# A change to a kernel

A Trainium2 kernel in raw Bass. Each change is traced through the code before it is run; then its result is given, and at the end why.

## The inputs

From the reference program:

~~~python
D_MODEL = 1024
BATCH = 1
SEQ = 1024
DEPTH = 1
HEAD_DIM = 64
GDN_HEADS = 6
GDN_DIM = GDN_HEADS * HEAD_DIM
GDN_CONV = 4
GDN_CHUNK = 64
NSA_HEADS = 6
NSA_KV_HEADS = 2
NSA_GROUP = NSA_HEADS // NSA_KV_HEADS
NSA_DIM = NSA_HEADS * HEAD_DIM
NSA_KV_DIM = NSA_KV_HEADS * HEAD_DIM
CMP_STRIDE = 16
CMP_LEN = 2 * CMP_STRIDE
SEL_BLOCK = 64
SEL_TOPK = 8
WINDOW = 512
Q_BLOCK = 128
CONV_CH = 256
CONV_WIDTH = 31
MIX_DIM = GDN_DIM + NSA_DIM + CONV_CH
D_FF = 2816
FFN_CONV = 3
ROPE_THETA = 10000.0
EPS = 1e-6
NEG = -1e30
FORCE = 1e4
SPLIT_SIZES = (GDN_DIM, GDN_DIM, GDN_DIM, GDN_DIM, GDN_HEADS, GDN_HEADS,
               NSA_DIM, NSA_KV_DIM, NSA_KV_DIM, NSA_KV_DIM, NSA_KV_DIM, NSA_KV_DIM, NSA_KV_DIM,
               3 * NSA_HEADS, 2 * CONV_CH)
IN_DIM = sum(SPLIT_SIZES)
kernel_name = "hybrid_gdn_nsa_conformer_block"
_drawn_inputs = setup_inputs
def setup_inputs(seed: int = 0) -> dict:
    key = jax.random.key(seed)
    ks = jax.random.split(key, 26)
    f32 = jnp.float32
    nrm = lambda k, shape, sc: jax.random.normal(k, shape, f32) * sc
    gain = lambda k, n: 1.0 + 0.05 * jax.random.normal(k, (DEPTH, n), f32)
    dt = jnp.exp(jax.random.uniform(ks[10], (DEPTH, GDN_HEADS), f32, math.log(1e-3), math.log(1e-1)))
    return {
        "x": jax.random.normal(ks[0], (BATCH, SEQ, D_MODEL), f32),
        "positions": (jnp.arange(SEQ, dtype=jnp.int32)[None, :]
                      + jax.random.randint(ks[1], (BATCH, 1), 0, SEQ, dtype=jnp.int32)),
        "norm_mix_pre": gain(ks[2], D_MODEL),
        "norm_mix_post": gain(ks[3], D_MODEL),
        "norm_ffn_pre": gain(ks[4], D_MODEL),
        "norm_ffn_post": gain(ks[5], D_MODEL),
        "w_in": nrm(ks[6], (DEPTH, D_MODEL, IN_DIM), D_MODEL ** -0.5),
        "w_out": nrm(ks[7], (DEPTH, MIX_DIM, D_MODEL), MIX_DIM ** -0.5),
        "gdn_conv_w": nrm(ks[8], (DEPTH, GDN_CONV, 3 * GDN_DIM), GDN_CONV ** -0.5),
        "gdn_a_log": jnp.log(jax.random.uniform(ks[9], (DEPTH, GDN_HEADS), f32, 1.0, 16.0)),
        "gdn_dt_bias": dt + jnp.log(-jnp.expm1(-dt)),
        "gdn_norm_g": gain(ks[11], HEAD_DIM),
        "nsa_cmp_wk": nrm(ks[12], (DEPTH, CMP_LEN, HEAD_DIM, HEAD_DIM), (CMP_LEN * HEAD_DIM) ** -0.5),
        "nsa_cmp_wv": nrm(ks[13], (DEPTH, CMP_LEN, HEAD_DIM, HEAD_DIM), (CMP_LEN * HEAD_DIM) ** -0.5),
        "nsa_cmp_pe_k": nrm(ks[14], (DEPTH, CMP_LEN, HEAD_DIM), 0.02),
        "nsa_cmp_pe_v": nrm(ks[15], (DEPTH, CMP_LEN, HEAD_DIM), 0.02),
        "cc_dw_w": nrm(ks[16], (DEPTH, CONV_WIDTH, CONV_CH), CONV_WIDTH ** -0.5),
        "cc_dw_b": nrm(ks[17], (DEPTH, CONV_CH), 0.02),
        "cc_ln_g": gain(ks[18], CONV_CH),
        "cc_ln_b": nrm(ks[19], (DEPTH, CONV_CH), 0.02),
        "ffn_w_up": nrm(ks[20], (DEPTH, D_MODEL, 2 * D_FF), D_MODEL ** -0.5),
        "ffn_conv_w": nrm(ks[21], (DEPTH, FFN_CONV, 2 * D_FF), FFN_CONV ** -0.5),
        "ffn_w_down": nrm(ks[22], (DEPTH, D_FF, D_MODEL), D_FF ** -0.5),
    }
def setup_inputs(seed=0):
    import zlib
    import numpy as np
    out = dict(_drawn_inputs(seed))
    spreads = {}
    factors = {'nsa_cmp_pe_k': 22.322, 'nsa_cmp_pe_v': 4.584, 'cc_dw_b': 3.027, 'cc_ln_b': 5.28}
    for name, (base, spread) in spreads.items():
        noise = np.random.default_rng([zlib.crc32(name.encode()), seed]).standard_normal(out[name].shape)
        drawn = base * np.exp(spread * noise) if base else spread * noise
        out[name] = __import__('jax').numpy.asarray(drawn.astype(out[name].dtype))
    for name, factor in factors.items():
        out[name] = (out[name] * factor).astype(out[name].dtype)
    return out
~~~

## The kernel

This version passes the check below. Parts that the changes do not touch are left out, as marked.

~~~python
import math
from contextlib import ExitStack
import numpy as np
import concourse.bass as bass
from concourse import mybir
F32 = mybir.dt.float32
BF16 = mybir.dt.bfloat16
I32 = mybir.dt.int32
ACT = mybir.ActivationFunctionType
ALU = mybir.AluOpType
AX = mybir.AxisListType
P = 128
S = 1024
D = 1024
NT = S // P
KD = D // P
HD = 64
GH = 6
GDIM = GH * HD
CH = 64
NH = 6
KV = 2
GRP = NH // KV
# ... lines 24 to 26 left out
SLC = 64
NSLC = S // SLC
TOPK = 8
# ... lines 30 to 38 left out
_W = (GDIM, GDIM, GDIM, GDIM, GH, GH, NH * HD, 128, 128, 128, 128, 128, 128, 3 * NH, 2 * CCH)
_O = [sum(_W[:i]) for i in range(len(_W) + 1)]
(C_GQ, C_GK, C_GV, C_GZ, C_GA, C_GB, C_NQ, C_NKC, C_NVC, C_NKS, C_NVS, C_NKW, C_NVW, C_NG, C_CU, IN_DIM) = _O
CM_BLOCKS = [(C_CU, 512), (C_GQ, 384), (C_GK, 384), (C_GV, 384), (C_NKC, 256)]
TM_BLOCKS = [(C_GZ, GDIM + 2 * GH), (C_NKS, 512), (C_NQ, NH * HD + 3 * NH)]
# ... lines 44 to 56 left out
def bc(ap, dim, n):
    v = ap.unsqueeze(dim)
    shape = list(v.shape)
    shape[dim] = n
    return v.broadcast_to(shape)
class Count:
    def __init__(self, sem):
        self.sem, self.n = sem, 0
# ... lines 65 to 77 left out
NCM = len(CM_BLOCKS)
def merge(*lists):
    tagged = [((i + 0.5) / len(l), n, s) for n, l in enumerate(lists) for i, s in enumerate(l)]
# ... lines 81 to 117 stand in the diff
    "wo_mm": ("cm_done", 15),
    "v_tp": ("h_tp", 8),
    "up_mm": ("tm_done", 24),
# ... lines 121 to 167 left out
def build(nc, a, out, scratch):
    ctx = ExitStack()
    with ctx:
        sem_names = {}
        def sem(name):
            if name not in sem_names:
                sem_names[name] = ctx.enter_context(nc.semaphore(name))
            return sem_names[name]
# ... lines 176 to 180 left out
        psum = ctx.enter_context(nc.psum_tensor("psum", [P, 8, 512], F32))
# ... lines 182 to 253 left out
        nmx, psums, coef = small([2]), small([2 * NH]), small([NH])
        pg = small([CH + 1])
        imp, rank = small([NSLC]), small([NSLC])
# ... lines 257 to 299 left out
        Tbd = mix1([GH, P])
        Xc, Tc, MIc = Drhs, qg, kb
# ... lines 302 to 315 left out
        oacc = mix2([NH, HD])
        otmp = mix2([NH, HD])
# ... lines 318 to 385 left out
        def conf_act(act):
# ... lines 387 to 393 left out
            act.wait_ge(sem("tm_done"), 3 * NT)
            act.activation(mix_hi[:, 6:8, :], cact, ACT.Copy).then_inc(sem("cc_hi"), 1)
        nsa_pt = [s for s in MIX if s[0] in ("Nq", "Nc2", "Nidx", "NT", "No")]
# ... lines 397 to 403 stand in the diff
        LO, HI = slice(0, CH), slice(CH, P)
        def mixer_loads(sp):
            sp.dma_start(dtb, a["gdn_dt_bias"][0].partition_broadcast(P)).then_inc(sem("gp_in"), 16)
            sp.dma_start(alog, a["gdn_a_log"][0].partition_broadcast(P)).then_inc(sem("gp_in"), 16)
            sp.wait_ge(sem("wc_zero"), 1)
            for w, dst, name in (("nsa_cmp_wk", wck, "wck_in"), ("nsa_cmp_wv", wcv, "wcv_in")):
                if dst is wcv:
                    sp.wait_ge(sem("wc_zero"), 2)
                for kv in range(KV):
                    r = slice(HD * kv, HD * kv + HD)
                    sp.dma_start(dst[r, :, HD * kv:HD * kv + HD], a[w][0].rearrange("l d e -> d l e")).then_inc(sem(name), 16)
            sp.wait_ge(sem("vc_out"), 4)
            for p, kv in ((0, 0), (1, 1), (2, 1)):
                sp.dma_start(vcbd[CH:CH + NCMP, p, HD:P], qn.rearrange("p h d -> p (h d)")[0:NCMP, P + HD * kv:P + HD * kv + HD])\
                    .then_inc(sem("vcbd_in"), 16)
        def mixer_pool(pool):
# ... lines 420 to 429 left out
            keep(tri, [[1, NSLC], [-1, NSLC]], 0, 0, 0.0, ALU.is_gt)
# ... lines 431 to 437 left out
            fill(blk_of[0:NSLC], 1.0)
# ... lines 439 to 494 left out
            pool.tensor_tensor(o[:, :, 1, :], s_[:, :, 0, :], c_[:, :, 1, :], ALU.add).then_inc(sem("kc_rot"), 1)
            pool.wait_ge(sem("kcT_out"), 1)
            pool.wait_ge(sem("vcbd_in"), 48)
            for m in (Sbd, kbTp, qTp, LTbd, Tbd, MIbd, QTbd[0], QTbd[1], qpad):
                pool.memset(m, 0.0).then_inc(sem("mix_zero"), 1)
            def scaled(dst, src, by, t):
                return pool.tensor_tensor(dst, src, bc(by[:, GH * t:GH * t + GH], 2, HD), ALU.mult)
            def A1b(t):
# ... lines 503 to 510 left out
            def A3a(t):
                if t:
                    pool.wait_ge(sem("g_uwm"), 2 * t)
                pool.tensor_tensor(Drhs, bc(Umask, 1, GH), bc(graw[:, GH * t:GH * t + GH], 2, CH), ALU.mult).then_inc(sem("g_drhs"), 1)
                pool.wait_ge(sem("g_DT"), t + 1)
                pool.tensor_tensor(DTs, DTc, bc(strict, 1, GH), ALU.mult).then_inc(sem("g_DTs"), 1)
            def A3b(t):
# ... lines 518 to 524 left out
            def C1(t):
                pool.wait_ge(sem("c_on"), t + 1)
                pool.tensor_tensor(on, on, zab[:, t, 0:GDIM].rearrange("p (h d) -> p h d", h=GH), ALU.mult).then_inc(sem("c_og"), 1)
            def C2(t):
                pool.wait_ge(sem("c_hi"), t + 1)
                tok = slice(t * P, (t + 1) * P)
                pool.tensor_tensor(mix_lo[:, 0:3, tok], mtmp, mix_hi[:, 0:3, tok], ALU.subtract).then_inc(sem("m_lo"), 1)
            def Nc1(t):
                if t == 0:
# ... lines 534 to 553 stand in the diff
            act.wait_ge(sem("gp_e"), 1)
            act.activation(stat_a, stat_a, ACT.Ln, bias=ones_c).then_inc(sem("gp_e"), 1)
            act.activation(alog, alog, ACT.Exp).then_inc(sem("gp_e"), 1)
            act.activation(stat_c, zab[:, :, GDIM + GH:], ACT.Exp, scale=-1.0).then_inc(sem("gp_e"), 1)
# ... lines 558 to 568 left out
            for p, kv in ((0, 0), (1, 0), (2, 1)):
                act.activation(vcbd[0:NCMP, p, 0:HD], vc[:, HD * kv:HD * kv + HD], ACT.Copy).then_inc(sem("vc_out"), 1)
            act.activation(flat(qn)[0:NCMP, P:2 * P], vc, ACT.Copy).then_inc(sem("vc_out"), 1)
            act.wait_ge(sem("kcT_mm"), 1)
            act.activation(kcT, psum[:, 2, 0:CH], ACT.Copy).then_inc(sem("kcT_out"), 1)
            def A1a(t):
                act.wait_ge(sem("g_qk"), t + 1)
                if t == 0:
                    act.wait_ge(sem("mix_zero"), 9)
                else:
# ... lines 579 to 584 stand in the diff
                act.activation(rs, rs, ACT.Exp, scale=-0.5).then_inc(sem("g_rs"), 1)
            def A2a(t):
                act.wait_ge(sem("g_t1"), 2 * t + 2)
                act.activation(kTn, psum[:, 1, 0:GDIM].rearrange("p (h c) -> p h c", h=3), ACT.Copy).then_inc(sem("g_kT"), 1)
            def A2b(t):
                act.wait_ge(sem("g_t2"), 2 * t + 2)
                ps = psum[:, 1, 0:GDIM].rearrange("p (h c) -> p h c", h=3)
                for par, rows in enumerate((LO, HI)):
                    act.activation(qTp[rows, :, par, :], ps[rows], ACT.Copy).then_inc(sem("g_qT"), 1)
# ... lines 594 to 603 stand in the diff
                act.wait_ge(sem("g_uwm"), 2 * t + 1)
                act.activation(flat(uu[t % 2]), psum[:, 0, 0:GDIM], ACT.Copy).then_inc(sem("g_uw"), 1)
                act.wait_ge(sem("g_uwm"), 2 * t + 2)
                act.activation(flat(nwT[t % 2]), psum[:, 1, 0:GDIM], ACT.Copy, scale=-1.0).then_inc(sem("g_uw"), 1)
# ... lines 608 to 613 stand in the diff
                act.activation(rs2, rs2, ACT.Exp, scale=-0.5).then_inc(sem("c_rs"), 1)
            def C2(t):
                act.wait_ge(sem("c_tp"), t + 1)
                tok = slice(t * P, (t + 1) * P)
                act.activation(flat(mtmp), psum[:, 2, 0:GDIM], ACT.Copy, scale=gng).then_inc(sem("c_m"), 1)
                act.wait_ge(sem("c_m"), t + 1)
                act.activation(mix_hi[:, 0:3, tok], mtmp, ACT.Copy).then_inc(sem("c_hi"), 1)
            def Nq(t):
                act.wait_ge(sem("n_ptm"), pt_use(("Nq", t)) + 1)
                ps = psum[:, 6, 0:GDIM].rearrange("p (g c) -> p g c", g=GRP)
                act.activation(qpad[LO, 0], ps[LO], ACT.Copy).then_inc(sem("n_q"), 1)
                act.activation(qpad[HI, 1], ps[HI], ACT.Copy).then_inc(sem("n_pt"), 1)
            def Nc1(t):
                act.wait_ge(sem("n_csc"), t + 1)
                act.activation(flat(csc), flat(csc), ACT.Exp).then_inc(sem("n_cex"), 1)
            def Nc2(t):
                u = pt_use(("Nc2", t))
                act.wait_ge(sem("n_ptm"), u + 1)
                act.activation(PTs[u % 2][:, 0:GDIM], psum[:, 6, 0:GDIM], ACT.Copy).then_inc(sem("n_pt"), 1)
            def Nidx(t):
                act.wait_ge(sem("n_ptm"), pt_use(("Nidx", t)) + 1)
                act.activation(selT[0:NSLC], psum[0:NSLC, 6, 0:2 * P].rearrange("p (k c) -> p k c", k=KV), ACT.Copy).then_inc(sem("n_pt"), 1)
            def Ns(t, kind, h):
                k0, k1 = key_blocks(t, kind)
                u = s_use(t, kind, h)
                n = (k1 - k0) * P
                act.wait_ge(sem("n_mx"), u + 1)
                act.activation(Pb[u % 2][:, 0:n], psum[:, 4:6, :].rearrange("p a b -> p (a b)")[:, 0:n], ACT.Exp,
                               bias=nmx[:, u % 2:u % 2 + 1], accum_out=psums[:, NH * kind + h:NH * kind + h + 1]).then_inc(sem("n_exp"), 1)
            def NT_(t, kind, h, n):
                u = pt_use(("NT", t, kind, h, n))
                b0, b1 = batches(t, kind)[n]
                act.wait_ge(sem("n_ptm"), u + 1)
                act.activation(PTs[u % 2][:, 0:(b1 - b0) * P], psum[:, 6, 0:(b1 - b0) * P], ACT.Copy).then_inc(sem("n_pt"), 1)
            def No(t):
                act.wait_ge(sem("n_ptm"), pt_use(("No", t)) + 1)
                tok = slice(t * P, (t + 1) * P)
# ... lines 651 to 657 stand in the diff
            own = Count(sem("dve_own2"))
            def then(ins):
                own.up(ins)
# ... lines 661 to 665 left out
            then(v.tensor_tensor(y3, zab[:, :, GDIM:GDIM + GH], bc(dtb, 1, NT), ALU.add))
            v.scalar_tensor_tensor(out=stat_b, in0=beta, scalar=-1.0, in1=beta, op0=ALU.mult, op1=ALU.max).then_inc(sem("gp_abs"), 1)
            v.wait_ge(sem("gp_e"), 5)
            then(v.scalar_tensor_tensor(out=graw, in0=beta, scalar=0.0, in1=stat_a, op0=ALU.max, op1=ALU.add))
            g3 = graw.rearrange("p (t h) -> p t h", h=GH)
            v.scalar_tensor_tensor(out=g3, in0=g3, scalar=-1.0, in1=bc(alog, 1, NT), op0=ALU.mult, op1=ALU.mult).then_inc(sem("graw"), 1)
            then(v.tensor_scalar(stat_c, stat_c, 1.0, None, ALU.add))
            then(v.reciprocal(beta.rearrange("p (t h) -> p t h", h=GH), stat_c))
            then(v.tensor_scalar(gate, gate, 1.0, None, ALU.add))
            then(v.reciprocal(gate, gate))
            v.wait_ge(sem("kc_mm"), 1)
            ps = psum[0:NCMP, 0, 0:P].rearrange("p (c d) -> p c d", d=32)
            for tab, dst in ((cos_t, vn), (sin_t, on)):
# ... lines 679 to 687 stand in the diff
                v.tensor_tensor(kn, psum[:, 1, 0:GDIM].rearrange("p (h d) -> p h d", h=GH), bc(rs[:, GH:], 2, HD), ALU.mult)\
                    .then_inc(sem("g_n"), 1)
            def A1b(t):
                v.wait_ge(sem("g_v"), t + 1)
                v.tensor_tensor(vb, psum[:, 0, 0:GDIM].rearrange("p (h d) -> p h d", h=GH),
                                bc(beta[:, GH * t:GH * t + GH], 2, HD), ALU.mult).then_inc(sem("g_vb"), 1)
            def A2a(t):
                v.wait_ge(sem("g_t1"), 2 * t + 2)
                ps = psum[:, 0, 0:GDIM].rearrange("p (h c) -> p h c", h=3)
                for par, rows in enumerate((LO, HI)):
                    v.tensor_copy(kbTp[rows, :, par, :], ps[rows]).then_inc(sem("g_kbT"), 1)
            def A2b(t):
                v.wait_ge(sem("g_t2"), 2 * t + 2)
                v.tensor_copy(flat(qgT[t % 2]), psum[:, 0, 0:GDIM]).then_inc(sem("g_qgT"), 1)
            def A3a(t):
                v.wait_ge(sem("g_DTs"), t + 1)
                v.wait_ge(sem("g_kk"), t + 1)
                then(v.tensor_tensor(flat(LTc), psum[:, 1, 0:GDIM], flat(DTs), ALU.mult))
# ... lines 706 to 708 left out
            def A3b(t):
# ... lines 710 to 712 left out
                v.tensor_tensor(flat(QTc), psum[:, 0, 0:GDIM], flat(DTc), ALU.mult).then_inc(sem("g_QTc"), 1)
            def M(t, l):
                v.wait_ge(sem("g_M"), LEVELS * t + l + 1)
                v.tensor_tensor(MIc, psum[:, 0, 0:GDIM].rearrange("p (h c) -> p h c", h=GH), bc(nm[:, l], 1, GH), ALU.mult)\
                    .then_inc(sem("g_MIc"), 1)
                v.wait_ge(sem("g_MIc"), LEVELS * t + l + 1)
                for rows in (LO, HI):
                    d_, s_ = bd(MIbd, MIc, rows)
                    v.tensor_copy(d_, s_).then_inc(sem("g_MI"), 1)
            def XT(t, l):
                v.wait_ge(sem("g_Tc"), LEVELS * t + l + 1)
                for rows in (LO, HI):
                    d_, s_ = bd(Tbd, Tc.rearrange("p h d -> p (h d)").rearrange("p (h c) -> p h c", h=GH), rows)
                    v.tensor_copy(d_, s_).then_inc(sem("g_Tbd"), 1)
            def B1(t, c):
# ... lines 728 to 730 left out
                v.tensor_tensor(flat(vn)[rows], psum[rows, 2, 0:GDIM], flat(uu[t % 2])[rows], ALU.add).then_inc(sem("b_vn"), 1)
                v.wait_ge(sem("b_o1"), n + 1)
                then(v.tensor_tensor(Sbd, Sbd, bc(EGL[:, t, c], 2, P), ALU.mult))
            def B2(t, c):
                n = 2 * t + c
                v.wait_ge(sem("b_dm"), n + 1)
# ... lines 737 to 745 stand in the diff
            heads = lambda ap: ap.rearrange("p (h d) -> p h d", h=NH)
            def Nc1(t):
                v.wait_ge(sem("n_cm"), t + 1)
                ps = heads(psum[:, 4, 0:GDIM])
                then(v.tensor_reduce(cmx, ps, AX.X, ALU.max))
# ... lines 751 to 780 stand in the diff
                        v.wait_ge(sem("n_ptm"), pt_use(("Nidx", t - 1)) + 1)
                    v.tensor_scalar(selb[:, kv], rank, float(TOPK), NEG, ALU.is_ge, ALU.mult).then_inc(sem("n_sel"), 1)
            def Ns(t, kind, h):
                k0, k1 = key_blocks(t, kind)
                u = s_use(t, kind, h)
                n = (k1 - k0) * P
                v.wait_ge(sem("n_sm"), u + 1)
                v.tensor_reduce(nmx[:, u % 2:u % 2 + 1], psum[:, 4:6, :].rearrange("p a b -> p (a b)")[:, 0:n], AX.X, ALU.max,
                                negate=True).then_inc(sem("n_mx"), 1)
            def Ne(t, kind):
# ... lines 791 to 804 stand in the diff
            pe.wait_ge(sem("tm_act"), 3 * NT)
            pe.wait_ge(sem("rot_mul"), 2 * NT)
            for i, m in enumerate((Ucum, SL, half_ones[0], half_ones[1])):
# ... lines 808 to 823 left out
            flat = lambda x: x.rearrange("p h d -> p (h d)")
            def A1a(t):
                if t:
                    pe.wait_ge(sem("g_uw"), 2 * t)
                tok = slice(t * P, (t + 1) * P)
                for i in range(2):
                    for p in range(3):
                        ins = pe.transpose(psum[:, i, p * P:(p + 1) * P], qkvT[:, 3 * i + p, tok], ident)
                ins.then_inc(sem("g_qk"), 1)
            def A1b(t):
# ... lines 834 to 838 left out
            def A2a(t):
                blocks(1, flat(kn), "g_t1")
                pe.wait_ge(sem("g_vb"), t + 1)
                pe.wait_ge(sem("g_kq"), 2 * t + 2)
                blocks(0, flat(kb), "g_t1")
            def A2b(t):
                pe.wait_ge(sem("g_kT"), t + 1)
                blocks(1, flat(qn), "g_t2")
                pe.wait_ge(sem("g_kbT"), 2 * t + 2)
                blocks(0, flat(qg), "g_t2")
# ... lines 849 to 854 left out
            def A3a(t):
                pe.wait_ge(sem("g_qgT"), t + 1)
                pe.wait_ge(sem("g_drhs"), t + 1)
                o = psum[:, 0, 0:GDIM].rearrange("p (h c) -> p h c", h=GH)
                pe.matmul(o, identb, bc(maskD, 1, GH), start=True, stop=True, skip_group_check=True)
# ... lines 860 to 862 left out
            def A3b(t):
                pe.wait_ge(sem("g_DT"), t + 1)
                products(0, qTp, "g_qk2")
            def M(t, l):
# ... lines 867 to 869 left out
                else:
                    pe.wait_ge(sem("g_Tc"), LEVELS * t + l)
                    if l >= 2:
                        pe.wait_ge(sem("g_X"), 4 * t + l - 1)
                o = psum[:, 0, 0:GDIM].rearrange("p (h c) -> p h c", h=GH)
                pe.matmul(o, identb, bc(negI, 1, GH), start=True, stop=True, skip_group_check=True)
                x = [Ic] * GH if l == 0 else [(MIc if l == 1 else Xc)[:, h] for h in range(GH)]
# ... lines 877 to 889 stand in the diff
                    r = Ic if l == 0 else tc_[:, h * CH:(h + 1) * CH]
                    ins = pe.matmul(psum[:, 0, h * CH:(h + 1) * CH], MIbd[:, h], r, start=True, stop=True)
                ins.then_inc(sem("g_Tm"), 1)
            def A4(t):
                pe.wait_ge(sem("g_Tbd"), 2 * LEVELS * (t + 1))
                pe.wait_ge(sem("g_kk2"), 2 * t + 2)
                for h in range(GH):
                    ins = pe.matmul(psum[:, 0, h * HD:(h + 1) * HD], Tbd[:, h], vb[:, h], start=True, stop=True)
                ins.then_inc(sem("g_uwm"), 1)
                for h in range(GH):
                    rows = (LO, HI)[h % 2]
                    ins = pe.matmul(psum[rows, 1, (h // 2) * P:(h // 2 + 1) * P], kbg[:, h], Tbd[:, h], start=True, stop=True)
                ins.then_inc(sem("g_uwm"), 1)
            def B1(t, c):
# ... lines 904 to 919 left out
            def B2(t, c):
                rows = (LO, HI)[c]
                pe.wait_ge(sem("b_vn"), 2 * t + c + 1)
                for p in range(3):
                    ins = pe.matmul(psum[:, 2, p * P:(p + 1) * P], flat(kdec[t % 2])[rows, p * P:(p + 1) * P],
                                    flat(vn)[rows, p * P:(p + 1) * P], start=True, stop=True)
                ins.then_inc(sem("b_dm"), 1)
            def B3(t):
# ... lines 928 to 932 left out
            def C2(t):
                pe.wait_ge(sem("c_og"), t + 1)
                pe.wait_ge(sem("b_S"), 4 * t + 4)
                blocks(2, flat(on), "c_tp")
            def pt_free(step):
                u = pt_use(step)
                if u:
                    pe.wait_ge(sem("n_pt"), u)
            def Nq(t):
                pt_free(("Nq", t))
                for g in range(GRP):
                    ins = pe.transpose(psum[:, 6, g * P:(g + 1) * P], qr[:, t, g].rearrange("p k d -> p (k d)"), ident)
                ins.then_inc(sem("n_ptm"), 1)
            def Nc1(t):
                pe.wait_ge(sem("n_pt"), pt_use(("Nq", t)) + 1)
                pe.wait_ge(sem("n_q"), t + 1)
                if t:
                    pe.wait_ge(sem("n_exp"), 2 * NH * t)
                else:
                    pe.wait_ge(sem("gp_exp"), 6)
                o = psum[:, 4, 0:GDIM].rearrange("p (h c) -> p h c", h=NH)
                pe.matmul(o, identb, bc(cmask[:, t], 1, NH), start=True, stop=True, skip_group_check=True)
                for h in range(NH):
                    ins = pe.matmul(o[:, h], qpad[:, h // GRP, h % GRP], kcT, start=False, stop=True, skip_group_check=True)
                ins.then_inc(sem("n_cm"), 1)
            def Nc2(t):
                pt_free(("Nc2", t))
# ... lines 960 to 962 left out
                ins.then_inc(sem("n_ptm"), 1)
            def o_free(n):
                t, k = divmod(n, 3)
                if k == 0 and t:
                    pe.wait_ge(sem("n_ot"), 2 * t)
                elif k == 1:
                    pe.wait_ge(sem("n_oc"), t + 1)
                elif k == 2:
                    pe.wait_ge(sem("n_ot"), 2 * t + 1)
            def Nc3(t):
                u = pt_use(("Nc2", t))
                pe.wait_ge(sem("n_pt"), u + 1)
                o_free(3 * t)
                for p in range(3):
                    ins = pe.matmul(psum[:, 7, p * P:(p + 1) * P], PTs[u % 2][:, p * P:(p + 1) * P], vcbd[:, p], start=True, stop=True)
                ins.then_inc(sem("n_om"), 1)
            def Nidx(t):
                pt_free(("Nidx", t))
                pe.wait_ge(sem("n_sel"), 2 * (t - 3))
                for kv in range(KV):
                    ins = pe.transpose(psum[0:NSLC, 6, kv * P:(kv + 1) * P], selb[:, kv], ident)
                ins.then_inc(sem("n_ptm"), 1)
            def Ns(t, kind, h):
                k0, k1 = key_blocks(t, kind)
                u = s_use(t, kind, h)
                kv, g = divmod(h, GRP)
                if u % (2 * NH):
# ... lines 990 to 992 left out
                if kind == 0 and h == 0 and t >= 4:
                    pe.wait_ge(sem("n_pt"), pt_use(("Nidx", t)) + 1)
                for c0 in range(k0, k1, 4):
                    c1 = min(c0 + 4, k1)
                    bank = 4 + (c0 - k0) // 4
                    o = psum[:, bank, 0:(c1 - c0) * P]
                    last = c1 == k1
                    sel = kind == 0 and t >= 4
                    far_c = kind == 1 and t >= WINDOW // P and c0 == k0
                    ins = pe.matmul(o, qpad[:, kv, g], kT2[:, kind, c0 * P:c1 * P], start=True, stop=True, skip_group_check=True)
                    if sel:
                        ins = pe.matmul(o, selT[0:NSLC, kv], blk_of[0:NSLC, c0 * P:c1 * P], start=False, stop=True,
# ... lines 1005 to 1010 left out
            def NT_(t, kind, h, n):
                step = ("NT", t, kind, h, n)
                pt_free(step)
                u = s_use(t, kind, h)
                pe.wait_ge(sem("n_exp"), u + 1)
                k0, _ = key_blocks(t, kind)
                b0, b1 = batches(t, kind)[n]
                for b in range(b0, b1):
                    ins = pe.transpose(psum[:, 6, (b - b0) * P:(b - b0 + 1) * P], Pb[u % 2][:, (b - k0) * P:(b - k0 + 1) * P], ident)
                ins.then_inc(sem("n_ptm"), 1)
            def NV(t, kind, h, n):
                u = pt_use(("NT", t, kind, h, n))
                pe.wait_ge(sem("n_pt"), u + 1)
                if h == 0 and n == 0:
                    o_free(3 * t + 1 + kind)
                k0, k1 = key_blocks(t, kind)
                b0, b1 = batches(t, kind)[n]
                kv = h // GRP
                for b in range(b0, b1):
                    ins = pe.matmul(psum[:, 7, h * HD:(h + 1) * HD], PTs[u % 2][:, (b - b0) * P:(b - b0 + 1) * P],
                                    vsw[:, b, kind, kv * HD:kv * HD + HD], start=(h == 0 and b == k0), stop=True,
                                    skip_group_check=True)
                if h == NH - 1 and b1 == k1:
                    ins.then_inc(sem("n_om"), 1)
            def No(t):
                pt_free(("No", t))
                pe.wait_ge(sem("n_acc"), 2 * t + 2)
# ... lines 1038 to 1044 stand in the diff
            for name, t in W_ORDER:
                steps[name](t)
        def wout_loads(sp):
            for c in range(KD):
                if c < 4:
                    sp.wait_ge(sem("m_lo"), NT)
                    sp.wait_ge(sem("mn_lo"), NT)
# ... lines 1052 to 1064 left out
        def wout_act(act):
            for c in range(KD):
                act.wait_ge(*late(f"wo_st{c % 4}", 16 * (c // 4 + 1)))
                act.activation(wo_hi[:, c], wo_st[c % 4], ACT.Copy).then_inc(late("wo_hi")[0], 1)
# ... lines 1069 to 1075 left out
            def W2(t):
# ... lines 1077 to 1083 left out
                act.activation(h2_hi[:, :, t * P:(t + 1) * P], hg2[t % 2], ACT.Copy).then_inc(late("v_hi")[0], 1)
            wrun(dict(W1=W1, W2=W2))
        def wout_pool(pool):
# ... lines 1087 to 1089 left out
            def W1(t):
                pool.wait_ge(*late("w_y", t + 1))
                pool.wait_ge(*late(f"xr_in{t % 2}", 16 * (t // 2 + 1)))
                pool.tensor_tensor(x1[t % 2], x1[t % 2], xr[t % 2], ALU.add).then_inc(late("x1")[0], 1)
# ... lines 1094 to 1120 left out
        def wout_pe(pe):
            pe.wait_ge(*late("wo_lo", KD))
            pe.wait_ge(sem("cc_lo"), 1)
            pe.wait_ge(sem("m_lo"), NT)
            pe.wait_ge(sem("mn_lo"), NT)
# ... lines 1126 to 1146 left out
        def up_loads(sp):
            sp.wait_ge(sem("mn_lo"), NT)
            sp.wait_ge(sem("m_lo"), NT)
# ... lines 1150 to 1155 left out
        def up_act(act):
            def split(i, s, after):
# ... lines 1158 to 1160 left out
                act.activation(up_hi[s], up_st[s], ACT.Copy).then_inc(late("up_hi")[0], 1)
            def body(i, more):
                for s in range(2):
# ... lines 1164 to 1166 left out
                    for g in range(2):
                        act.activation(y_up[s][:, g], up_ps[s][:, g], ACT.Copy, scale=wcol[s][:, 4 + g:5 + g]).then_inc(late("up_tap")[0], 1)
# ... lines 1169 to 1173 left out
                    act.activation(act_hi[:, bass.ds(j, 1)].rearrange('p o c -> p (o c)'), prod[s], ACT.Copy).then_inc(late("a_hi")[0], 1)
# ... lines 1175 to 1198 left out
        def up_dve(v):
            taps = pcol[:, PC_FCONV:PC_FCONV + 6 * NF].rearrange("p (l j) -> p l j", j=NF)
            def body(i, first):
                for s in range(2):
# ... lines 1203 to 1208 left out
                    for g in range(2):
                        ps = up_ps[s][:, g]
                        v.scalar_tensor_tensor(out=y_up[s][:, g, 1:S], in0=ps[:, 0:S - 1], scalar=wcol[s][:, 2 + g:3 + g],
                                               in1=y_up[s][:, g, 1:S], op0=ALU.mult, op1=ALU.add).then_inc(late("up_c1")[0], 1)
                        v.wait_ge(*late("up_c1", 2 * j + g + 1))
                        v.scalar_tensor_tensor(out=y_up[s][:, g, 2:S], in0=ps[:, 0:S - 2], scalar=wcol[s][:, g:g + 1],
                                               in1=y_up[s][:, g, 2:S], op0=ALU.mult, op1=ALU.add).then_inc(late("up_conv")[0], 1)
# ... lines 1216 to 1265 left out
        def down_act(act):
            for n in range(2):
                def body(i, first):
                    for s in range(2):
# ... lines 1270 to 1272 left out
                        elif n and s == 0:
                            act.wait_ge(*late("dn_mm", NF - 1))
                        elif n:
                            act.wait_ge(*late("dn_t", NT))
                        act.activation(dn_hi[s], dn_st[s], ACT.Copy).then_inc(late("dn_hi")[0], 1)
# ... lines 1278 to 1283 stand in the diff
                act.wait_ge(*late("f_sq", t + 1))
                act.activation(wrs[:, t:t + 1], wss[:, t:t + 1], ACT.Ln, bias=eps_c, scale=1.0 / D).then_inc(late("f_ln")[0], 1)
                act.wait_ge(*late("f_ln", t + 1))
                act.activation(wrs[:, t:t + 1], wrs[:, t:t + 1], ACT.Exp, scale=-0.5).then_inc(late("f_rs")[0], 1)
        def down_pool(pool):
# ... lines 1289 to 1292 left out
            for t in range(NT):
                pool.wait_ge(*late("f_y", t + 1))
                pool.wait_ge(*late(f"x1r{t % 2}", 16 * (t // 2 + 1)))
                pool.tensor_tensor(y_dn[:, t], y_dn[:, t], x1r[t % 2], ALU.add).then_inc(late("fin")[0], 1)
# ... lines 1297 to 1306 left out
        def down_pe(pe):
            pe.wait_ge(*late("a_lo", NF))
            pe.wait_ge(*late("up_conv", 2 * NF))
            for n in range(2):
                def step(k, s, count, place):
# ... lines 1312 to 1321 left out
                step(0, 0, NF * n + 1, "first")
                step(1, 1, NF * n + 2, "")
                with pe.Fori(1, NF // 2 - 1) as i:
                    for s in range(2):
                        step(2 * i + s, s, 2 * i + s + 1 + NF * n, "")
                step(NF - 2, 0, NF * n + NF - 1, "")
                step(NF - 1, 1, NF * n + NF, "last")
        def h_hi(act, t):
            act.wait_ge(sem("h_gained"), t + 1)
            act.activation(hT_hi[:, :, t * P:(t + 1) * P], x_hg[t % 2], ACT.Copy).then_inc(sem("h_hi"), 1)
# ... lines 1332 to 1334 left out
        def kt_copy(act, t):
            act.wait_ge(sem("kT_done"), t + 1)
            act.activation(kT2[:, :, t * P:(t + 1) * P],
                           tp_ps[t % 2][:, 0:256].rearrange("p (w c) -> p w c", w=2), ACT.Copy).then_inc(sem("kT_out"), 1)
        def h_gain(v, t):
# ... lines 1340 to 1343 left out
            v.tensor_tensor(x_hg[t % 2], ps, bc(pcol[:, PC_GMIX:PC_GMIX + KD], 2, P), ALU.mult).then_inc(sem("h_gained"), 1)
# ... lines 1345 to 1401 left out
        def _(pool):
# ... lines 1403 to 1424 left out
            for b in range(len(BLOCKS)):
                if b == NCM + 1:
                    for t in range(NT):
# ... lines 1428 to 1435 left out
                        pool.tensor_tensor(o[:, :, :, 1, :], vs[:, :, :, 0, :], vc[:, :, :, 1, :], ALU.add).then_inc(sem("rot"), 1)
                if b == NCM + 2:
                    for t in range(NT):
# ... lines 1439 to 1444 left out
                        pool.tensor_tensor(o[:, :, :, 1, :], vs[:, :, :, 0, :], vc[:, :, :, 1, :], ALU.add).then_inc(sem("rot"), 1)
# ... lines 1446 to 1452 left out
        def _(act):
# ... lines 1454 to 1463 left out
            def split_hi(b):
# ... lines 1465 to 1470 left out
                for c in range(4):
# ... lines 1472 to 1474 left out
                    act.activation(wb_hi[b % 2][:, 2 * c:2 * c + 2, 0:n], wst[c][:, :, 0:n], ACT.Copy).then_inc(sem("w_hi"), 1)
# ... lines 1476 to 1482 left out
            for b in range(NCM):
                for _, j in [x for x in CM_ORDER if x[0] == b]:
                    ps = cm_ps[i % 2]
                    act.wait_ge(sem("cm_done"), i + 1)
                    if b == 0:
                        if j < 2:
                            act.activation(cacc[:, j], ps, ACT.Copy).then_inc(sem("cu_out"), 1)
# ... lines 1490 to 1504 left out
            for b in range(3):
                for t in range(NT):
# ... lines 1507 to 1509 left out
                    if b == 0:
                        act.activation(zab[:, t, 0:GDIM], ps[:, 0:GDIM], ACT.Silu).then_inc(sem("z_out"), 1)
                        act.activation(zab[:, t, GDIM:], ps[:, GDIM:GDIM + 2 * GH], ACT.Copy).then_inc(sem("tm_act"), 1)
                    elif b == 1:
                        act.activation(vsw[:, t], ps.rearrange("p (w c) -> p w c", w=4)[:, 1:4:2, :], ACT.Copy).then_inc(sem("tm_act"), 1)
                        if t >= 1:
                            kt_copy(act, t - 1)
                    else:
                        act.activation(gate[:, t], ps[:, 384:402], ACT.Copy).then_inc(sem("tm_act"), 1)
# ... lines 1519 to 1528 left out
        def _(v):
            own = Count(sem("dve_own"))
            def rope_tables():
# ... lines 1532 to 1552 left out
                v.tensor_scalar(turns, turns, -1.0, math.pi / 2, ALU.mult, ALU.add).then_inc(sem("rope_arg"), 1)
# ... lines 1554 to 1583 left out
            for b in range(NCM):
                for _, j in [x for x in CM_ORDER if x[0] == b]:
# ... lines 1586 to 1603 left out
                    elif b == 4:
# ... lines 1605 to 1607 left out
                        for half in range(2):
                            pe_ = pcol[:, pe0 + STRIDE * half:pe0 + STRIDE * half + STRIDE]
                            v.tensor_tensor(dst[:, half].rearrange("p (n l) -> p n l", l=STRIDE),
                                            ps.rearrange("p (n l) -> p n l", l=STRIDE), bc(pe_, 1, S // STRIDE),
                                            ALU.add).then_inc(sem("cat_out"), 1)
# ... lines 1613 to 1743 left out
~~~

## The check

Each version is built for the chip and then run in the instruction-level simulator with its race detector on. The run must end, and the outputs must be finite and agree with the reference within bounds. A version can fail by a data race, a semaphore race, a deadlock, NaN or inf, wrong values, a read of memory that it has not written, or a refusal by the build. The simulator fills memory that was never written with NaN and refuses most reads of bytes that still belong to an earlier tile.

## Change 1, to the kernel above

~~~diff
--- before.py
+++ after.py
@@ -81,37 +81,69 @@
     return [s for _, _, s in sorted(tagged, key=lambda x: x[:2])]
 LEVELS = 6
 def gdn_prepare(t):
-    steps = [("A1a", t), ("A1b", t), ("A2a", t), ("A2b", t), ("A3a", t), ("A3b", t)]
+    steps = [("A1a", t), ("A1r", t), ("A1s", t), ("A1n", t), ("A1b", t), ("A2a", t), ("A2b", t), ("A3a", t), ("A3b", t)]
     for l in range(LEVELS):
-        steps += [("M", t, l), ("XT", t, l)]
+        steps.append(("M", t, l))
+        if 1 <= l < LEVELS - 1:
+            steps.append(("X", t, l))
+        steps.append(("XT", t, l))
     return steps + [("A4", t)]
 def gdn_scan(t):
-    return [("B1", t, 0), ("B2", t, 0), ("B1", t, 1), ("B2", t, 1), ("B3", t), ("C1", t), ("C2", t)]
+    return [("B1", t, 0), ("B2", t, 0), ("B1", t, 1), ("B2", t, 1), ("B3", t), ("C1", t), ("C1r", t), ("C1s", t), ("C1n", t), ("C2", t)]
 def win_blocks(t):
     return max(0, t - WINDOW // P), t + 1
 def key_blocks(t, kind):
     return (0, t + 1) if kind == 0 else win_blocks(t)
 def batches(t, kind):
     k0, k1 = key_blocks(t, kind)
-    return [(b, min(b + 4, k1)) for b in range(k0, k1, 4)]
+    n = -(-(k1 - k0) // 4)
+    cut = [k0 + (k1 - k0) * i // n for i in range(n + 1)]
+    return list(zip(cut, cut[1:]))
+GAP = "gap"
+RANK_PARTS = 4
 def nsa(t):
-    steps = [("Nq", t), ("Nc1", t), ("Nc2", t), ("Nc3", t)]
-    if (t + 1) * P > TOPK * SLC:
-        steps.append(("Nidx", t))
-    heads = [(kind, h) for kind in range(2) for h in range(NH)]
+    chosen = (t + 1) * P > TOPK * SLC
+    steps = [("Nq", t), GAP, ("Nc1", t), GAP, ("Ns", t, 1, 0), GAP, ("Nc1b", t)]
+    heads = [(kind, h) for kind in (1, 0) for h in range(NH)]
+    ranks = [("Nr", t, kv, part) for kv in range(KV) for part in range(RANK_PARTS)] if chosen else []
     for i, (kind, h) in enumerate(heads):
-        if i == 0:
-            steps.append(("Ns", t, kind, h))
         if i + 1 < len(heads):
             steps.append(("Ns", t) + heads[i + 1])
         for n in range(len(batches(t, kind))):
-            steps += [("NT", t, kind, h, n), ("NV", t, kind, h, n)]
+            steps += [("NT", t, kind, h, n), GAP, ("NV", t, kind, h, n), GAP]
+        if kind == 1 and h < 4:
+            steps += ranks[2 * h:2 * h + 2]
+        if kind == 1 and h == 4 and chosen:
+            steps += [("Nidx", t), GAP]
         if h == NH - 1:
             steps.append(("Ne", t, kind))
-    return steps + [("No", t)]
-MIX = gdn_prepare(0)
+            if kind == 1:
+                steps += [("Nc2", t), GAP, ("Nc3", t), GAP]
+    return steps + [GAP, ("No", t)]
+def cost(step):
+    if step[0] in ("NT", "NV"):
+        b0, b1 = batches(step[1], step[2])[step[4]]
+        return b1 - b0
+    if step[0] == "Ns":
+        k0, k1 = key_blocks(step[1], step[2])
+        return k1 - k0 + 1
+    return 3 if step[0] in ("Nq", "Nc1", "Nc2", "Nc3", "No") else 1 if step[0] == "Nidx" else 0
+def fill_gaps(steps, fillers):
+    total = sum(map(cost, steps))
+    out, done, used = [], 0.0, 0
+    for s in steps:
+        if s == GAP:
+            n = int(len(fillers) * done / total)
+            out += fillers[used:n]
+            used = n
+        else:
+            out.append(s)
+            done += cost(s)
+    return out + fillers[used:]
+GDN = gdn_prepare(0)
 for _t in range(NT):
-    MIX += merge(nsa(_t), gdn_scan(_t), gdn_prepare(_t + 1) if _t + 1 < NT else [("pass",)])
+    GDN += merge(gdn_scan(_t), gdn_prepare(_t + 1)) if _t + 1 < NT else gdn_scan(_t)
+MIX = fill_gaps([_s for _t in range(NT) for _s in nsa(_t)], GDN)
 def uses(kinds, upto):
     return sum(1 for s in MIX[:upto] if s[0] in kinds)
 LATE = {
@@ -397,7 +429,7 @@
         def pt_use(step):
             return nsa_pt.index(step)
         def s_use(t, kind, h):
-            return 2 * NH * t + NH * kind + h
+            return 2 * NH * t + NH * (1 - kind) + h
         def bd(dst, src, rows):
             c = slice(rows.start, rows.stop)
             return dst[rows, :, c], src[rows]
@@ -534,20 +566,26 @@
                     pool.wait_ge(sem("n_pcn"), 1)
                     pool.affine_select(out=csc, in_=csc, compare_op=ALU.is_ge, fill=0.0, base=-(CLEN - 1),
                                        pattern=[[0, NH], [-STRIDE, CH]], channel_multiplier=1).then_inc(sem("n_pc0"), 1)
+            def add(t, n):
+                pool.wait_ge(sem("n_ot"), 2 * t + n + 1)
+                pool.tensor_tensor(oacc, oacc, otmp, ALU.add).then_inc(sem("n_acc"), 1)
+            def Nc3(t):
+                add(t, 0)
             def Ne(t, kind):
-                pool.wait_ge(sem("n_ot"), 2 * t + kind + 1)
-                pool.tensor_tensor(oacc, oacc, otmp, ALU.add).then_inc(sem("n_acc"), 1)
+                if kind == 0:
+                    add(t, 1)
             def No(t):
                 pool.wait_ge(sem("n_hi"), t + 1)
                 tok = slice(t * P, (t + 1) * P)
                 pool.tensor_tensor(mix_lo[:, 3:6, tok], mtmp_n, mix_hi[:, 3:6, tok], ALU.subtract).then_inc(sem("mn_lo"), 1)
-            run(dict(A1b=A1b, A3a=A3a, A3b=A3b, C1=C1, C2=C2, Nc1=Nc1, Ne=Ne, No=No))
+            run(dict(A1b=A1b, A3a=A3a, A3b=A3b, C1n=C1, C2=C2, Nc1b=Nc1, Nc3=Nc3, Ne=Ne, No=No))
         def run(steps):
             for step in MIX:
                 if step[0] in steps:
                     steps[step[0]](*step[1:])
         def mixer_act(act):
             flat = lambda x: x.rearrange("p h d -> p (h d)")
+            act.preload_act_table_set("natural_log_exp_and_others")
             act.wait_ge(sem("gp_abs"), 1)
             act.wait_ge(sem("mix_consts"), 1)
             act.activation(stat_a, stat_b, ACT.Exp, scale=-1.0).then_inc(sem("gp_e"), 1)
@@ -579,6 +617,7 @@
                     act.wait_ge(sem("g_QT"), 2 * t)
                 for i in range(2):
                     act.activation(flat(sq)[:, GDIM * i:GDIM * i + GDIM], psum[:, i, 0:GDIM], ACT.Square).then_inc(sem("g_sq"), 1)
+            def A1s(t):
                 act.wait_ge(sem("g_ss"), t + 1)
                 act.activation(rs, ss, ACT.Ln, bias=eps_c).then_inc(sem("g_ln"), 1)
                 act.wait_ge(sem("g_ln"), t + 1)
@@ -594,10 +633,10 @@
             def A3a(t):
                 act.wait_ge(sem("g_D"), t + 1)
                 act.activation(flat(DTc), psum[:, 0, 0:GDIM], ACT.Exp).then_inc(sem("g_DT"), 1)
+            def X(t, l):
+                act.wait_ge(sem("g_Xm"), 4 * t + l)
+                act.activation(flat(Xc), psum[:, 1, 0:GDIM], ACT.Copy).then_inc(sem("g_X"), 1)
             def XT(t, l):
-                if 1 <= l < LEVELS - 1:
-                    act.wait_ge(sem("g_Xm"), 4 * t + l)
-                    act.activation(flat(Xc), psum[:, 1, 0:GDIM], ACT.Copy).then_inc(sem("g_X"), 1)
                 act.wait_ge(sem("g_Tm"), LEVELS * t + l + 1)
                 act.activation(flat(Tc), psum[:, 0, 0:GDIM], ACT.Copy).then_inc(sem("g_Tc"), 1)
             def A4(t):
@@ -608,6 +647,7 @@
             def C1(t):
                 act.wait_ge(sem("b_o"), t + 1)
                 act.activation(flat(sq2), psum[:, 3, 0:GDIM], ACT.Square).then_inc(sem("c_sq"), 1)
+            def C1s(t):
                 act.wait_ge(sem("c_ss"), t + 1)
                 act.activation(rs2, ss2, ACT.Ln, bias=eps_c, scale=1.0 / HD).then_inc(sem("c_ln"), 1)
                 act.wait_ge(sem("c_ln"), t + 1)
@@ -651,7 +691,7 @@
                 act.activation(flat(mtmp_n), psum[:, 6, 0:GDIM], ACT.Copy).then_inc(sem("n_pt"), 1)
                 act.wait_ge(sem("n_pt"), pt_use(("No", t)) + 1)
                 act.activation(mix_hi[:, 3:6, tok], mtmp_n, ACT.Copy).then_inc(sem("n_hi"), 1)
-            run(dict(A1a=A1a, A2a=A2a, A2b=A2b, A3a=A3a, XT=XT, A4=A4, C1=C1, C2=C2, Nq=Nq, Nc1=Nc1, Nc2=Nc2,
+            run(dict(A1a=A1a, A1s=A1s, A2a=A2a, A2b=A2b, A3a=A3a, X=X, XT=XT, A4=A4, C1=C1, C1s=C1s, C2=C2, Nq=Nq, Nc1=Nc1, Nc2=Nc2,
                      Nidx=Nidx, Ns=Ns, NT=NT_, No=No))
         def mixer_dve(v):
             flat = lambda x: x.rearrange("p h d -> p (h d)")
@@ -679,9 +719,10 @@
                 v.tensor_tensor(flat(dst)[0:NCMP, 0:P].rearrange("p (c d) -> p c d", d=32), ps, bc(tab[0:NCMP, NT], 1, 4), ALU.mult)\
                     .then_inc(sem("kc_mul"), 1)
             v.wait_ge(sem("mix_zero"), 9)
-            def A1a(t):
+            def A1r(t):
                 v.wait_ge(sem("g_sq"), 2 * t + 2)
                 v.tensor_reduce(ss, sq, AX.X, ALU.add).then_inc(sem("g_ss"), 1)
+            def A1n(t):
                 v.wait_ge(sem("g_rs"), t + 1)
                 v.scalar_tensor_tensor(out=qn, in0=psum[:, 0, 0:GDIM].rearrange("p (h d) -> p h d", h=GH), scalar=HD ** -0.5,
                                        in1=bc(rs[:, 0:GH], 2, HD), op0=ALU.mult, op1=ALU.mult).then_inc(sem("g_n"), 1)
@@ -737,9 +778,10 @@
                 ps = psum[:, 2, 0:GDIM].rearrange("p (h c) -> p h c", h=3)
                 for rows in (LO, HI):
                     v.tensor_tensor(Sbd[rows, :, rows], Sbd[rows, :, rows], ps[rows, :, rows], ALU.add).then_inc(sem("b_S"), 1)
-            def C1(t):
+            def C1r(t):
                 v.wait_ge(sem("c_sq"), t + 1)
                 v.tensor_reduce(ss2, sq2, AX.X, ALU.add).then_inc(sem("c_ss"), 1)
+            def C1n(t):
                 v.wait_ge(sem("c_rs"), t + 1)
                 v.tensor_tensor(on, psum[:, 3, 0:GDIM].rearrange("p (h d) -> p h d", h=GH), bc(rs2, 2, HD), ALU.mult).then_inc(sem("c_on"), 1)
             gates = gate.rearrange("p t (h k) -> p t h k", k=3)
@@ -751,30 +793,34 @@
                 if t:
                     v.wait_ge(sem("n_ptm"), pt_use(("Nc2", t - 1)) + 1)
                 v.tensor_tensor(csc, ps, bc(cmx, 2, CH), ALU.subtract).then_inc(sem("n_csc"), 1)
+            def Nc1b(t):
                 v.wait_ge(sem("n_cex"), t + 1)
                 then(v.tensor_reduce(csum, csc, AX.X, ALU.add))
                 then(v.reciprocal(csum, csum))
                 v.tensor_tensor(csc, csc, bc(csum, 2, CH), ALU.mult).then_inc(sem("n_pcn"), 1)
             def Nc3(t):
-                v.wait_ge(sem("n_om"), 3 * t + 1)
+                v.wait_ge(sem("n_om"), 3 * t + 2)
                 if t:
-                    v.wait_ge(sem("n_ptm"), pt_use(("No", t - 1)) + 1)
-                v.tensor_tensor(oacc, heads(psum[:, 7, 0:GDIM]), bc(gates[:, t, :, 0], 2, HD), ALU.mult).then_inc(sem("n_oc"), 1)
-            def Nidx(t):
+                    v.wait_ge(sem("mn_lo"), t)
+                v.tensor_tensor(otmp, heads(psum[:, 7, 0:GDIM]), bc(gates[:, t, :, 0], 2, HD), ALU.mult).then_inc(sem("n_ot"), 1)
+            def Nr(t, kv, part):
                 i4 = t - 4
-                for kv in range(KV):
+                of_i, of_j = bc(imp, 1, NSLC), bc(imp, 2, NSLC)
+                if part == 0:
                     pcs = csc[:, GRP * kv:GRP * kv + GRP].rearrange("p g n -> p n g")
                     if kv == 0:
                         then(v.memset(pg[:, 0:1], 0.0))
                     then(v.tensor_reduce(pg[:, 1:1 + CH], pcs, AX.X, ALU.add))
                     then(v.tensor_reduce(imp, pg[:, 1:1 + CH].rearrange("p (j i) -> p j i", i=4), AX.X, ALU.add))
+                elif part == 1:
                     then(v.tensor_tensor(imp, imp, pg[:, 0:CH].rearrange("p (j i) -> p j i", i=4)[:, :, 0], ALU.add))
                     then(v.tensor_tensor(imp, imp, scored[:, i4], ALU.mult))
                     then(v.tensor_tensor(imp, imp, forced[:, i4], ALU.add))
-                    of_i, of_j = bc(imp, 1, NSLC), bc(imp, 2, NSLC)
+                elif part == 2:
                     then(v.tensor_tensor(cmpe, of_i, of_j, ALU.is_equal))
                     then(v.tensor_tensor(cmpe, cmpe, tri, ALU.mult))
                     then(v.tensor_tensor(cmpg, of_i, of_j, ALU.is_gt))
+                else:
                     then(v.tensor_tensor(cmpg, cmpg, cmpe, ALU.add))
                     then(v.tensor_reduce(rank, cmpg, AX.X, ALU.add))
                     if kv == 0 and i4:
@@ -791,14 +837,17 @@
                 v.wait_ge(sem("n_exp"), s_use(t, kind, NH - 1) + 1)
                 then(v.reciprocal(coef, psums[:, NH * kind:NH * kind + NH]))
                 then(v.tensor_tensor(coef, coef, gates[:, t, :, 1 + kind], ALU.mult))
-                v.wait_ge(sem("n_om"), 3 * t + 2 + kind)
+                v.wait_ge(sem("n_om"), 3 * t + (1 if kind else 3))
+                o = heads(psum[:, 7, 0:GDIM])
                 if kind:
+                    if t:
+                        v.wait_ge(sem("n_ptm"), pt_use(("No", t - 1)) + 1)
+                    v.tensor_tensor(oacc, o, bc(coef, 2, HD), ALU.mult).then_inc(sem("n_oc"), 1)
+                else:
                     v.wait_ge(sem("n_acc"), 2 * t + 1)
-                elif t:
-                    v.wait_ge(sem("mn_lo"), t)
-                v.tensor_tensor(otmp, heads(psum[:, 7, 0:GDIM]), bc(coef, 2, HD), ALU.mult).then_inc(sem("n_ot"), 1)
-            run(dict(A1a=A1a, A1b=A1b, A2a=A2a, A2b=A2b, A3a=A3a, A3b=A3b, M=M, XT=XT, B1=B1, B2=B2, C1=C1,
-                     Nc1=Nc1, Nc3=Nc3, Nidx=Nidx, Ns=Ns, Ne=Ne))
+                    v.tensor_tensor(otmp, o, bc(coef, 2, HD), ALU.mult).then_inc(sem("n_ot"), 1)
+            run(dict(A1r=A1r, A1n=A1n, A1b=A1b, A2a=A2a, A2b=A2b, A3a=A3a, A3b=A3b, M=M, XT=XT, B1=B1, B2=B2, C1r=C1r,
+                     C1n=C1n, Nc1=Nc1, Nc1b=Nc1b, Nc3=Nc3, Nr=Nr, Ns=Ns, Ne=Ne))
         def mixer_pe(pe):
             pe.wait_ge(sem("graw"), 1)
             pe.wait_ge(sem("mix_consts"), 1)
@@ -877,13 +926,13 @@
                 for h in range(GH):
                     ins = pe.matmul(o[:, h], LTbd[:, h], x[h], start=False, stop=True, skip_group_check=True)
                 ins.then_inc(sem("g_M"), 1)
+            def X(t, l):
+                pe.wait_ge(sem("g_MIc"), LEVELS * t + l + 1)
+                pe.wait_ge(sem("g_Tbd"), 2 * (LEVELS * t + l))
+                for h in range(GH):
+                    ins = pe.matmul(psum[:, 1, h * CH:(h + 1) * CH], Tbd[:, h], MIc[:, h], start=True, stop=True)
+                ins.then_inc(sem("g_Xm"), 1)
             def XT(t, l):
-                if 1 <= l < LEVELS - 1:
-                    pe.wait_ge(sem("g_MIc"), LEVELS * t + l + 1)
-                    pe.wait_ge(sem("g_Tbd"), 2 * (LEVELS * t + l))
-                    for h in range(GH):
-                        ins = pe.matmul(psum[:, 1, h * CH:(h + 1) * CH], Tbd[:, h], MIc[:, h], start=True, stop=True)
-                    ins.then_inc(sem("g_Xm"), 1)
                 pe.wait_ge(sem("g_MI"), 2 * (LEVELS * t + l + 1))
                 tc_ = Tc.rearrange("p h d -> p (h d)")
                 for h in range(GH):
@@ -1038,7 +1087,7 @@
                 for p in range(3):
                     ins = pe.transpose(psum[:, 6, p * P:(p + 1) * P], flat(oacc)[:, p * P:(p + 1) * P], ident)
                 ins.then_inc(sem("n_ptm"), 1)
-            run(dict(A1a=A1a, A1b=A1b, A2a=A2a, A2b=A2b, A3a=A3a, A3b=A3b, M=M, XT=XT, A4=A4, B1=B1, B2=B2, B3=B3,
+            run(dict(A1a=A1a, A1b=A1b, A2a=A2a, A2b=A2b, A3a=A3a, A3b=A3b, M=M, X=X, XT=XT, A4=A4, B1=B1, B2=B2, B3=B3,
                      C2=C2, Nq=Nq, Nc1=Nc1, Nc2=Nc2, Nc3=Nc3, Nidx=Nidx, Ns=Ns, NT=NT_, NV=NV, No=No))
         W_ORDER = [x for t in range(NT + 1) for x in ([("W1", t)] if t < NT else []) + ([("W2", t - 1)] if t else [])]
         def wrun(steps):
@@ -1278,6 +1327,7 @@
                 body(0, True)
                 with act.Fori(1, NF // 2) as i:
                     body(i, False)
+            act.preload_act_table_set("natural_log_exp_and_others")
             for t in range(NT):
                 act.wait_ge(*late("y_out", NT + t + 1))
                 act.activation(junk2, y_dn[:, t], ACT.Square, accum_out=wss[:, t:t + 1]).then_inc(late("f_sq")[0], 1)
~~~

### Trace

1. Hunks in order.
- Schedule: `gdn_prepare` and `gdn_scan` get split steps (A1r, A1s, A1n, X, C1r, C1s, C1n). `batches` is cut evenly. `nsa` runs kind 1 (window) before kind 0 (selected) and puts Nc2/Nc3 after `("Ne", t, 1)`. `fill_gaps` replaces the three-way `merge`.
- `s_use`: kind 1 takes uses 0..5 of each t, kind 0 takes 6..11.
- Pool: `add` on `oacc`/`otmp` now runs at Nc3 and at Ne kind 0, with n_ot and n_acc; the csc mask runs at Nc1b.
- Activation: table preload; A1a, XT and C1 are split.
- DVE: A1a and C1 are split; Nc1 becomes Nc1/Nc1b; Nc3 writes `otmp` and raises n_ot; Nidx becomes Nr in four parts; Ne kind 1 writes `oacc` and raises n_oc, Ne kind 0 writes `otmp` and raises n_ot.
- PE: X is taken out of XT (bank 1, g_Xm, g_X).
- `down_act`: a second table preload.

2. Split GDN steps. For t=0, Activation A1a squares banks 0 and 1 and raises g_sq to 2. DVE A1r waits `2 * t + 2` = 2 and raises g_ss to 1. Activation A1s waits g_ss 1, and its Exp raises g_rs. DVE A1n waits g_rs 1. In the step list A1r, A1s and A1n follow A1a and precede A1b, so each queue meets them in dependency order. C1, C1r, C1s, C1n form the same chain through c_sq, c_ss, c_rs and c_on. Every name is registered in the matching `run(dict(...))`. This place closes.

3. The X split. X is emitted for l = 1..4, between M and XT, the same range as the removed `if 1 <= l < LEVELS - 1`. g_Xm therefore still counts four per t, and PE M's wait `4 * t + l - 1` at l=2 is `4t+1`, met by X(t,1). The PE, Activation and DVE order inside the chain is unchanged.

4. `batches` and `fill_gaps`. At t=0 kind 1, k0=0 and k1=1, so n=1 and cut=[0,1]. At t=4 kind 0, five blocks give cut=[0,2,5], at most three blocks per batch. At eight blocks, cut=[0,4,8], which fits four 128-column pieces in bank 6. GAP markers are never emitted, and `fillers[used:]` appends the rest, so no GDN step is lost.

5. `s_use`. For t=0, Ns(0,1,0) has u=0 and Ns(0,0,0) has u=6. This agrees with the issue order of `for kind in (1, 0)`, so n_sm, n_mx and n_exp count in issue order. The PE wait in Ns under `if u % (2 * NH):` is left out, so the wait guarding banks 4 and 5 cannot be checked. DVE Ne's `s_use(t, kind, NH - 1) + 1` is 6 for kind 1 and 12 for kind 0, in order.

6. Rank parts. For t=4, `ranks` holds 8 entries, taken two at a time after kind 1 heads 0..3. Nidx follows head 4, and Ns(4,0,0) is emitted only in the head 5 trip. DVE Nr therefore raises n_sel twice before PE Nidx needs `2 * (t - 3)` = 2. The selT dependency is satisfied in order.

7. Bank 7 hand-over, as a question: which wait does each group of matmuls into bank 7 perform, and does its increment come before it under the new order? The three groups at t=0 are now issued on PE as NV kind 1, Nc3, NV kind 0. The DVE consumers expect this: Ne kind 1 waits `3 * t + (1 if kind else 3)` = 1, Nc3 waits `3 * t + 2` = 2, and Ne kind 0 waits 3.

8. The PE side is `o_free`, printed in the kernel, and no hunk touches it. The neighbouring hunks start at 877→926 and 1038→1087, both shifted by 49, and none lies between them. It reads `t, k = divmod(n, 3)`, with `elif k == 1: pe.wait_ge(sem("n_oc"), t + 1)` and `elif k == 2: pe.wait_ge(sem("n_ot"), 2 * t + 1)`. The callers are also unchanged: Nc3 calls `o_free(3 * t)`, and NV at `h == 0 and n == 0` calls `o_free(3 * t + 1 + kind)`.

9. By hand at t=0, the first NV is NV(0,1,0,0), since kind 1 leads. `o_free(0 + 1 + 1)` is `o_free(2)`, so divmod gives t=0, k=2 and PE waits n_ot >= 1. The increments of n_ot are in DVE Nc3 and DVE Ne kind 0 only; Ne kind 1 raises n_oc instead. DVE Nc3(0) first waits `n_om` >= 2. n_om is raised by PE in two places: NV's `if h == NH - 1 and b1 == k1` and PE Nc3. Both come later on the PE queue than the stuck NV, so n_om stays at 0.

10. Could something else raise n_ot first? DVE reaches Ne(0,1) before Nc3(0) and itself waits n_om >= 1, which needs NV(0,1,5,0), behind the stuck NV. Ne(0,0) is later still. Pool raises n_acc and only waits on n_ot. The cycle is PE NV(0,1,0,0) → n_ot → DVE Nc3(0) → n_om → PE NV(0,1,5,0) and PE Nc3(0). No timing opens it. PE executes its stream in order, so waits after the stuck one do not run.

11. Does PE reach that wait? Before it come Nq(0), Nc1(0), Ns(0,1,0), Ns(0,1,1), NT(0,1,0,0) and some GDN fillers. NT waits n_exp 1, raised by Activation Ns(0,1,0), which depends on DVE's n_mx. NV first waits `n_pt` u+1, raised by Activation's NT. None of these printed waits depends on bank 7. If an unseen wait stopped PE sooner, the result would still be a hang.

12. Remaining places. `oacc` at t>=1 is rewritten after the n_ptm of No(t-1), so the transposes reading it are done. Nc3's `mn_lo` wait at t covers the other prior reader. `preload_act_table_set` is a builder call; the Trainium skill's page "ScalarE: Activation LUTs" names natural_log_exp_and_others as a set holding exp and ln, which fits its use. How the builder treats the call is not printed. `PTs[u % 2]` reuse is safe, because NV of use u-2 precedes the transpose of use u on PE, and the skill's TensorE page has matmuls complete in program order.

13. Weighing. The PE guard `o_free` still encodes the order Nc3, kind 0, kind 1, while schedule, DVE and Pool have moved to kind 1, Nc3, kind 0. The stall at t=0 holds on every schedule and comes early in the mixer. No printed line shows an earlier race or refusal. The forecast is that the simulator stops with PE waiting on n_ot and DVE waiting on n_om.

Verdict before the run: it deadlocks (chance of passing: 3 in 100).

### Result

The version deadlocked.

~~~text
DeadlockException: Deadlock detected!
simulate(): machine quiescent with 48 timeline(s) still parked — deadlock:
  core 0 I-1468: parked on SemWait { wait: SyncWait { sync_type: semaphore, id: 198, ant_name: Some("n_mx"), wait_mode: sem_ge_imm, wait_value: Some(3), wait_reg: None }, receive_overhead_ns: 8 }
  core 0 I-162: parked on SemWait { wait: SyncWait { sync_type: semaphore, id: 121, ant_name: Some("m_lo"), wait_mode: sem_ge_imm, wait_value: Some(8), wait_reg: None }, receive_overhead_ns: 0 }
  core 0 I-3189: parked on SemWait { wait: SyncWait { sync_type: semaphore, id: 232, ant_name: Some("n_sm"), wait_mode: sem_ge_imm, wait_value: Some(3), wait_reg: None }, receive_overhead_ns: 7 }
[cut]
~~~

## Trying a fix

Step 9 found this fault. The shown `n_sm` and `n_mx` waits for 3 fit it: PE stops at NV(0,1,0,0), before Ns(0,1,2). The list is cut before any PE wait on `n_ot`. Both `o_free` callers must number groups kind 1, Nc3, kind 0.

~~~diff
--- before.py
+++ after.py
@@ -1022,5 +1022,5 @@
                 u = pt_use(("Nc2", t))
                 pe.wait_ge(sem("n_pt"), u + 1)
-                o_free(3 * t)
+                o_free(3 * t + 1)
                 for p in range(3):
                     ins = pe.matmul(psum[:, 7, p * P:(p + 1) * P], PTs[u % 2][:, p * P:(p + 1) * P], vcbd[:, p], start=True, stop=True)
@@ -1072,5 +1072,5 @@
                 pe.wait_ge(sem("n_pt"), u + 1)
                 if h == 0 and n == 0:
-                    o_free(3 * t + 1 + kind)
+                    o_free(3 * t + (0 if kind else 2))
                 k0, k1 = key_blocks(t, kind)
                 b0, b1 = batches(t, kind)[n]
~~~

Kind 1 now waits `n_ot` >= 2t for t above 0, Nc3 waits `n_oc` >= t+1, and kind 0 waits `n_ot` >= 2t+1. Each count comes from the DVE reader of the preceding bank 7 group, which stands earlier in MIX. No new semaphore or space is used. The main risk is a hidden race: Nr reads `csc` on DVE without a printed wait on `n_pcn`. A later DVE instruction whose increment DVE waits for, the `memset` of `pg`, stands between the two, so a pass is likely. Chance of passing: 87 in 100.

The patched version failed with a data race.

~~~text
RaceCondition: Single-core race (core 0)
WRITE(arena) without proper synchronization with prior op READ(arena) which is Pool instruction #340, but this WRITE is only synchronized with Pool instructions through #339.
Prior Instruction I-967 :  PL TensorTensor wait:S[c_hi]>=7 out=[dt.bfloat16@arena_set+8960:[[106400, 128], [1024, 3], [1, 128]]] in=[dt.float32@arena_set+19584:[[53200, 128], [1, 384]], dt.bfloat16@arena_set+768:[[106400, 128], [1024, 3], [1, 128]]] op=AluOpType.subtract  update:S[m_lo]++1
Current Instruction I-2403 : ACT Activation wait:S[b_o]>=8 out=[dt.float32@arena_set+19584:[[53200, 128], [1, 384]]] in=[dt.float32@psum_set+1536:[[4096, 128], [1, 384]], 0, 1, 0] func=ActivationFunctionType.Square  update:S[c_sq]++1
~~~

### A second try, on top of the first

The first fault is gone: the mixer now runs on to `b_o` >= 8, so a fault it hid shows. Pool C2(6) waits `c_hi` >= 7 and reads `mtmp`; Activation C1(7) waits `b_o` >= 8 and squares bank 3 into `sq2`, at the same `arena_set+19584`, with no order after that read. C1 has no wait on `m_lo`, which only that subtract raises. The old merge put `nsa(t)` beside each scan, so NSA waits such as `n_acc` likely supplied the order by accident; `fill_gaps` moved the scans off those positions. The repair must hold each reuse until the previous C2 on Pool is finished. The first overwrite, the Square in C1, is the right place: it also covers the later write of `mtmp` in Activation C2.

~~~diff
--- before.py
+++ after.py
@@ -646,4 +646,6 @@
                 act.activation(flat(nwT[t % 2]), psum[:, 1, 0:GDIM], ACT.Copy, scale=-1.0).then_inc(sem("g_uw"), 1)
             def C1(t):
+                if t:
+                    act.wait_ge(sem("m_lo"), t)
                 act.wait_ge(sem("b_o"), t + 1)
                 act.activation(flat(sq2), psum[:, 3, 0:GDIM], ACT.Square).then_inc(sem("c_sq"), 1)
~~~

At t=7 the new wait asks `m_lo` >= 7, which Pool C2(6) supplies after reading `mtmp`. That step precedes C1(7) in the GDN list, so no cycle arises, and the eighth increment needs Activation C2(7), after the wait, so the count is not racy. The remaining risk is another buffer, in a left-out line, whose reuse leaned on the old interleaving, or a late semaphore placed by the old step counts. Chance of passing: 80 in 100.

The patched version passed the check.

The run confirms the bank 7 hand-over and the `m_lo` order together; the patched version was not run on a chip, and no run tested the `m_lo` wait without the `o_free` patch. The patch cures both faults. It keeps the new schedule, and the overlap of Activation's Square for tile t with Pool's subtract for tile t-1, which it forbids, is the race itself. That NSA waits gave the order before is a guess that leans on left-out lines.

## Why change 1 failed

A wait's increment must not lie behind that wait. Here that follows from the numbering in `o_free`, which encodes the order Nc3, kind 0, kind 1. Before the change the groups came in that order, so each wait had its increment ahead of it. The code decides the case: a chip would hang too, and the Trainium skill's page on hangs names unsatisfiable semaphore waits as a cause.

The second fault has its own rule: bytes that two buffers share may be written again by an engine's instruction only when a wait or an explicit drain, or a chain of them, orders that write after their last reader. The c_sq, c_ss, c_rs and c_on chain orders the steps within one tile, but not the previous tile's Pool reader against Activation's next Square. In the passing kernel each scan stood beside the attention steps of its own t, and no race was reported there.

The trace in hindsight. Steps 8 and 9 decided the deadlock, and step 10 closes the cycle. Step 13 is false in "DVE waiting on n_om": DVE stops earlier, on n_sm >= 3 in Ns(0,1,2), before it reaches Ne(0,1) or Nc3(0). Step 12 says the mn_lo wait "covers the other prior reader" of `oacc`; false, since that wait guards Nc3's write of `otmp`.

Step 2's "This place closes" is false for C1: its chain is complete within a tile, but `sq2` lies on the bytes of `mtmp`, which Pool C2 of the previous tile reads. The left-out allocation hid the overlap, and the race message shows it.

Step 5 left the wait under `if u % (2 * NH):` open. The counts of 3 show that PE passed it for u=1, and the patched version ran through the later uses without a report. Step 11's doubt about an earlier stop is settled: two score groups completed, and Activation, parked on n_mx >= 3 in Ns(0,1,2), had already passed its n_ptm wait in NT(0,1,0,0).

To carry over. When a schedule change reorders the users of a shared PSUM bank, recompute each user's free-bank wait by its new position, and check that the awaited increment does not depend on work queued behind that wait on the same engine. Check also each buffer that shares bytes with another: its reuse must be ordered after the last reader, directly or through other waits, and an order that the old interleaving supplied must be found again in the new one.
